# A change to a kernel

A Trainium2 kernel in raw Bass. Each change is traced through the code before it is run; then its result is given, and at the end why.

## The inputs

From the reference program:

~~~python
D_MODEL = 1024
BATCH = 1
SEQ = 512
DEPTH = 1
DEC_BATCH = 8
DEC_SEQ = 8
PAST_LEN = 4096
PAGE_SIZE = 128
H_M = 4
DH_M = D_MODEL // (2 * H_M)
W_M = H_M * DH_M
H_F = 8
DH_F = D_MODEL // (2 * H_F)
W_F = H_F * DH_F
D_MIX = W_M + W_F
N_IN = 4 * W_M + 2 * H_M + 3 * W_F + H_F
D_FF = -(-8 * D_MODEL // (3 * 256)) * 256
CHUNK = 128
Q_BLOCK = 128
FOX_F_BIAS = 4.0
EPS = 1e-6
kernel_name = 'hymba_mlstm_fox_decode_step'
_drawn_inputs = setup_inputs
def setup_inputs(seed: int = 0) -> dict:
    key = jax.random.key(seed)
    ks = jax.random.split(key, 24)
    n_pages = PAST_LEN // PAGE_SIZE
    n_pool = (DEC_BATCH * n_pages * 5) // 4
    nrm = lambda kk, shape, s=1.0: s * jax.random.normal(kk, shape, jnp.float32)
    return {
        'x_prompt': nrm(ks[0], (BATCH, SEQ, D_MODEL)),
        'x_sample': nrm(ks[1], (DEC_BATCH, DEC_SEQ, D_MODEL)),
        'cache_fox_k': nrm(ks[2], (DEPTH, n_pool, PAGE_SIZE, H_F, DH_F)),
        'cache_fox_v': nrm(ks[3], (DEPTH, n_pool, PAGE_SIZE, H_F, DH_F)),
        'cache_fox_logf': jax.nn.log_sigmoid(nrm(ks[4], (DEPTH, n_pool, PAGE_SIZE, H_F)) + FOX_F_BIAS),
        'page_table': jax.random.permutation(ks[5], n_pool)[: DEC_BATCH * n_pages].reshape(DEC_BATCH, n_pages).astype(jnp.int32),
        'state_mlstm_C': nrm(ks[6], (DEPTH, DEC_BATCH, H_M, DH_M, DH_M), 0.5),
        'state_mlstm_n': nrm(ks[7], (DEPTH, DEC_BATCH, H_M, DH_M), 0.5),
        'state_mlstm_m': nrm(ks[8], (DEPTH, DEC_BATCH, H_M)),
        'norm_mix_g': 1.0 + nrm(ks[9], (DEPTH, D_MODEL), 0.01),
        'w_in': nrm(ks[10], (DEPTH, D_MODEL, N_IN), D_MODEL ** -0.5),
        'b_m_igate': nrm(ks[11], (DEPTH, H_M), 0.1),
        'b_m_fgate': jnp.linspace(3.0, 6.0, H_M)[None, :] + nrm(ks[12], (DEPTH, H_M), 0.1),
        'b_f_fgate': FOX_F_BIAS + nrm(ks[13], (DEPTH, H_F), 0.1),
        'mlstm_head_g': 1.0 + nrm(ks[14], (DEPTH, W_M), 0.01),
        'w_out': nrm(ks[15], (DEPTH, D_MIX, D_MODEL), D_MIX ** -0.5),
        'norm_ffn_g': 1.0 + nrm(ks[16], (DEPTH, D_MODEL), 0.01),
        'w_gate': nrm(ks[17], (DEPTH, D_MODEL, D_FF), D_MODEL ** -0.5),
        'w_up': nrm(ks[18], (DEPTH, D_MODEL, D_FF), D_MODEL ** -0.5),
        'w_down': nrm(ks[19], (DEPTH, D_FF, D_MODEL), D_FF ** -0.5),
        'norm_final_g': 1.0 + nrm(ks[20], (D_MODEL,), 0.01),
    }
def setup_inputs(seed=0):
    import zlib
    import numpy as np
    out = dict(_drawn_inputs(seed))
    spreads = {}
    factors = {'cache_fox_logf': 3.644,
     'norm_mix_g': 2.931,
     'mlstm_head_g': 8.0,
     'norm_ffn_g': 8.0,
     'norm_final_g': 5.872}
    for name, (base, spread) in spreads.items():
        noise = np.random.default_rng([zlib.crc32(name.encode()), seed]).standard_normal(out[name].shape)
        drawn = base * np.exp(spread * noise) if base else spread * noise
        out[name] = jnp.asarray(drawn.astype(out[name].dtype))
    for name, factor in factors.items():
        out[name] = (out[name] * factor).astype(out[name].dtype)
    return out
~~~

## The kernel

This version passes the check below. Parts that the changes do not touch are left out, as marked.

~~~python
from contextlib import ExitStack
import numpy as np
import concourse.bass as bass
from concourse import mybir
F32 = mybir.dt.float32
F32R = mybir.dt.float32r
I32 = mybir.dt.int32
ALU = mybir.AluOpType
ACT = mybir.ActivationFunctionType
AX = mybir.AxisListType
P = 128
D = 1024
KT = D // P
SEQ, DB, DS = 512, 8, 8
NS = DB * DS
T = SEQ + NS
TH = T // 2
ST = SEQ // P
HM, DM = 4, 128
HF, DF = 8, 64
NJ = HF // 2
DFF = 2816
FT = DFF // P
PAGES, PAGE = 32, 128
PC = 4
NCH = PAGES // PC
CH = NCH + 1
PAST = PAGES * PAGE
EPS = 1e-6
NEG = -1e30
ROWS_F, ROWS_FF = 32, 64
GR = ROWS_FF + HF
QM, KM, VM, OM, QF, KF, VF = 0, 4, 8, 12, 16, 20, 24
NT_IN = 28
WT = KT * P
WSLOT = 2 * WT
ROUNDS = (12, 10)
U0_OUT = NT_IN
U0_FF = NT_IN + KT
H_AT, X_AT, W_AT = 0, 2 * KT * T, 3 * KT * T
PT_AT = W_AT + 6 * WT
ROWS_AT = PT_AT + NT_IN * T
ACT_AT = W_AT + 6 * WSLOT
STAGE_AT = ACT_AT + 2 * ROUNDS[0] * T
ARENA = STAGE_AT + 2 * T + 448
HALF, OTHER_HALF = range(0, PC // 2), range(PC // 2, PC)
OUT_EARLY = 7
# ... lines 48 to 80 left out
WIDE_COLS = 3 * P + NS + DB + DB * NS + 2 * P + NS
ROW_COLS = HM * P + HF * P + NS + 2 * T
def build(nc, A):
    ctx = ExitStack()
    with ctx:
        def sb(name, shape, dt=F32):
            return ctx.enter_context(nc.sbuf_tensor(name, shape, dt))
        def sem(name):
            return ctx.enter_context(nc.semaphore(name))
        PS = ctx.enter_context(nc.psum_tensor("PS", [P, 8, 512], F32))
# ... lines 91 to 93 left out
        epsc = sb("epsc", [P, 1])
# ... lines 95 to 102 left out
        ones = wide[:, o:o + P]; o += P
# ... lines 104 to 119 left out
        wg = sb("wg", [P, KT, GR])
# ... lines 121 to 145 left out
        def take(words):
            at[0] += words
            assert at[0] <= ARENA, at[0]
            return arena[:, at[0] - words:at[0]]
        def rounded(name, words):
            at[0] += words
            assert at[0] <= ARENA, at[0]
            return nc.alloc_sbuf_tensor_at(name, [P, words], F32R, offset=base + 4 * (at[0] - words))[:, :]
        at[0] = H_AT
        h_hi = rounded("h_hi", KT * T).rearrange("p (k t) -> p k t", k=KT)
        h_lo = rounded("h_lo", KT * T).rearrange("p (k t) -> p k t", k=KT)
# ... lines 157 to 159 left out
        xT = take(KT * T).rearrange("p (k t) -> p k t", k=KT)
        mixT = xT
        at[0] = W_AT
        w_raw_in = [take(WT) for _ in range(2)]
        w_hi_in = [rounded(f"w_hi_in{i}", WT) for i in range(2)]
        w_lo_in = [rounded(f"w_lo_in{i}", WT) for i in range(2)]
        assert at[0] == PT_AT
        PT = take(NT_IN * T).rearrange("p (n t) -> p n t", n=NT_IN)
# ... lines 168 to 174 left out
        sq = take(2 * T).rearrange("p (a t) -> p a t", a=2)
        rb = take(T)
# ... lines 177 to 215 left out
        bias = [take(PAST) for _ in range(2)]
        at[0] = W_AT
        w_raw = [take(WSLOT) for _ in range(2)]
        w_hi = [rounded(f"w_hi{i}", WSLOT) for i in range(2)]
        w_lo = [rounded(f"w_lo{i}", WSLOT) for i in range(2)]
        assert at[0] == ACT_AT
        act_hi = rounded("act_hi", ROUNDS[0] * T).rearrange("p (n t) -> p n t", n=ROUNDS[0])
        act_lo = rounded("act_lo", ROUNDS[0] * T).rearrange("p (n t) -> p n t", n=ROUNDS[0])
        stage = take(2 * T).rearrange("p (a t) -> p a t", a=2)
        bscr = nc.dram_tensor("bias_scratch", [DB, HF, PAST], F32, kind="Internal").ap()
        names = """const_in x_in x_again small_in state_in idx_in lg_in w_in0 w_in1
            k_in0 k_in1 k_in2 k_in3 k_first0 k_first1 k_first2 k_first3
            v_last0 v_last1 v_last2 v_last3 v_in0 v_in1 v_in2 v_in3 bias_in0 bias_in1 bias_out out_dma zeroed
            sq_ready sq_used root_done rinv_done h_ready
# ... lines 230 to 236 left out
            sum_read sum_ready pv_done o_ready ot_done ot_evac
            y_ready y_out passed""".split()
        S = {n: sem(n) for n in names}
        w_in = [S["w_in0"], S["w_in1"]]
        k_in = [S[f"k_in{i}"] for i in range(4)]
        v_in = [S[f"v_in{i}"] for i in range(4)]
        k_first = [S[f"k_first{i}"] for i in range(4)]
        v_last = [S[f"v_last{i}"] for i in range(4)]
        bias_in = [S["bias_in0"], S["bias_in1"]]
        def pair(b):
            return PS[:, b:b + 2, 0:TH]
        def halves(ap):
            return ap.rearrange("p (a t) -> p a t", a=2)
        def stepped(ap, offset, dims):
            return bass.AP(ap.tensor, ap.offset + offset, [ap.ap[0], *dims])
        def hold_here(eng):
            eng.sem_inc(S["passed"], 1)
        def pages(eng, ring, sems, cache, b, c, part=range(PC)):
            hold_here(eng)
            slot = c % 4
            for g in part:
                pg = eng.value_load(ptab[0:1, bass.ds(b * PAGES + c * PC + g, 1)], min_val=0,
                                    max_val=A["npool"] - 1)
                dst = ring[slot][:, g]
                if cache is A["K"]:
                    dst = dst.rearrange("p j k -> p (j k)")
                eng.dma_start(dst, cache[bass.ds(pg, 1), :, :].rearrange("a p n -> p (a n)"))\
                   .then_inc(sems[slot], 16)
        blk = ctx.enter_context(nc.Block())
        @blk.sync
        def _(sp):
            sp.dma_start(xT[:, :, :], A["x"]).then_inc(S["x_in"], 16)
            sp.dma_start(wide[:, :], A["wide"]).then_inc(S["const_in"], 16)
            sp.dma_start(rowc[:, :], A["rows"]).then_inc(S["const_in"], 16)
            sp.dma_start(gains[:, :], A["gains"]).then_inc(S["const_in"], 16)
            sp.dma_start(wg[:, :, :], A["wgate"]).then_inc(S["small_in"], 16)
            sp.dma_start(gbias[:, :], A["gbias"]).then_inc(S["small_in"], 16)
            sp.dma_start(ptab[:, :], A["ptab"]).then_inc(S["small_in"], 16)
            sp.dma_start(mst[:, :], A["m"]).then_inc(S["small_in"], 16)
            sp.dma_start(nst[:, :, :], A["n"]).then_inc(S["small_in"], 16)
            def stream(slots, src, n, words, u0):
                def load(i, s):
                    v = i * 2 + (u0 + s - 1)
                    if not (isinstance(i, int) and v < 1):
                        sp.wait_ge(S["wl_ready"], v)
                    a = src[i * 2 + s] if isinstance(i, int) else \
                        src[bass.ds(i * 2 + s, 1), :, :].rearrange("a p n -> p (a n)")
                    sp.dma_start(slots[s][:, 0:words], a).then_inc(w_in[s], 16)
                for s in range(2):
                    load(0, s)
                with sp.Fori(1, n // 2) as i:
                    for s in range(2):
                        load(i, s)
            stream(w_raw_in, A["win"], NT_IN, WT, 0)
            sp.wait_ge(S["unit_done"], NT_IN)
            sp.dma_start(ctm[:, :, :, :], A["C"]).then_inc(S["state_in"], 16)
            def load_keys(b, c):
                if c >= 4:
                    sp.wait_ge(S["sc_done"], b * CH + c - 3)
                elif not (isinstance(b, int) and b == 0):
                    sp.wait_ge(S["sc_done"], (b - 1) * CH + c + 5)
                pages(sp, kring, k_in, A["K"], b, c, HALF if isinstance(b, int) and b == 0 else range(PC))
            def load_bias(b, par, wait):
                if wait:
                    sp.wait_ge(S["sc_evac"], (b - 1) * CH)
                for h in range(HF):
                    src = bass.AP(bscr.tensor, b * (HF * PAST) + h * PAST, [[0, DS], [1, PAST]])
                    sp.dma_start(bias[par][h * DS:(h + 1) * DS, :], src).then_inc(bias_in[par], 16)
            sp.wait_ge(S["small_in"], 5 * 16)
            sp.wait_ge(S["bias_out"], 8 * 16)
# ... lines 307 to 315 left out
            def batch(b, next_par):
                for c in range(NCH):
                    load_keys(b, c)
                    if c == 3 and next_par is not None:
                        load_bias(b + 1, next_par, True)
# ... lines 321 to 326 left out
            for c in range(NCH):
                sp.wait_ge(S["pv_done"], (DB - 1) * CH + c - 3 if c >= 4 else (DB - 2) * CH + c + 5)
                pages(sp, vring, v_last, A["V"], DB - 1, c, OTHER_HALF)
            sp.wait_ge(S["pv_done"], DB * CH)
            stream(w_raw, A["wout"], KT, WT, U0_OUT)
            sp.wait_ge(S["mixed"], KT)
            sp.dma_start(xT[:, :, :], A["x"]).then_inc(S["x_again"], 16)
            u0 = U0_FF
            for r, n in enumerate(ROUNDS):
                stream(w_raw, A[f"wgu{r}"], n, 2 * WT, u0)
                stream(w_raw, A[f"wdown{r}"], KT, n * P, u0 + n)
                u0 += n + KT
            sp.wait_ge(S["y_ready"], KT)
            sp.dma_start(A["o_y"], y[:, :, :]).then_inc(S["y_out"], 16)
            sp.wait_ge(S["y_out"], 16)
        @blk.gpsimd
        def _(pool):
            nc.gpsimd.memset(epsc[:, :], EPS).then_inc(S["zeroed"], 1)
            nc.gpsimd.memset(ca[:, :], 0.0).then_inc(S["zeroed"], 1)
            nc.gpsimd.memset(qbd[:, :, :, :], 0.0).then_inc(S["zeroed"], 1)
            pool.dma_start(pidx[:, :], A["pidx"]).then_inc(S["idx_in"], 16)
            pool.wait_ge(S["idx_in"], 16)
            pool.wait_ge(S["nh_ready"], KT)
            for half in range(2):
                nc.gpsimd.indirect_dma_start(
                    lg[:, half, :, :].rearrange("p h k -> p (h k)"), None, A["logf"],
                    bass.IndirectOffsetOnAxis(ap=pidx[:, half:half + 1], axis=0)).then_inc(S["lg_in"], 16)
            def split_low(i, s, raw, hi, lo, words, u0):
                u = i * 2 + (u0 + s)
                pool.wait_ge(S["wh_ready"], u + 1)
                nc.gpsimd.tensor_tensor(lo[s][:, 0:words], raw[s][:, 0:words], hi[s][:, 0:words].bitcast(F32),
                                        ALU.subtract).then_inc(S["wl_ready"], 1)
            def split_lows(n, raw, hi, lo, words, u0):
                with pool.Fori(0, n // 2) as i:
                    for s in range(2):
                        split_low(i, s, raw, hi, lo, words, u0)
            split_lows(NT_IN, w_raw_in, w_hi_in, w_lo_in, WT, 0)
            pool.wait_ge(S["page_done"], 1)
            for b in range(DB):
                pool.dma_start(bscr[b].rearrange("h (g k) -> g h k", g=PAGES),
# ... lines 367 to 369 left out
            pool.dma_start(A["o_m"], mout[:, :]).then_inc(S["out_dma"], 16)
            pool.wait_ge(S["tile_evac"], NT_IN)
            pool.dma_start(A["o_kf"], PT[:, KF:KF + NJ, :]).then_inc(S["out_dma"], 16)
            pool.dma_start(A["o_vf"], PT[:, VF:VF + NJ, :]).then_inc(S["out_dma"], 16)
# ... lines 374 to 379 left out
            def queries(b, par):
                if not (isinstance(b, int) and b < 2):
                    pool.wait_ge(S["sc_done"], (b - 1) * CH)
                for p2 in range(2):
                    rows = slice(p2 * DF, p2 * DF + DF)
                    dst = stepped(qbd[rows, par, :, :], p2 * DS, [[NS + 2 * DS, NJ], [1, DS]])
                    nc.gpsimd.tensor_copy(dst, qf_new[rows, :, bass.ds(b * DS, DS)]).then_inc(S["q_ready"], 1)
# ... lines 387 to 396 left out
            def batch(b, par):
                for c in range(NCH):
                    if c >= 4:
                        pool.wait_ge(S["pv_done"], b * CH + c - 3)
                    elif not (isinstance(b, int) and b == 0):
                        pool.wait_ge(S["pv_done"], (b - 1) * CH + c + 5)
                    pages(pool, vring, v_in, A["V"], b, c, HALF if isinstance(b, int) and b == DB - 1 else range(PC))
                    if c == 2 and par is not None:
                        queries(b + 2, par)
# ... lines 406 to 419 left out
        def _(act):
            a = nc.scalar
            def root(n):
                act.wait_ge(S["sq_used"], KT * (n + 1))
                a.activation(halves(rb[:, :]), pair(0), ACT.Sqrt, bias=epsc[:, 0:1], scale=1.0 / D)\
                    .then_inc(S["root_done"], 1)
            act.wait_ge(S["zeroed"], 2)
            root(0)
            def split_high(u, s, raw, hi, words, first=False):
                act.wait_ge(w_in[s], (u - s) * 8 + 16)
                if not first:
                    act.wait_ge(S["unit_done"], u - 1)
                    act.wait_ge(S["wl_ready"], u - 1)
                a.copy(hi[s][:, 0:words], raw[s][:, 0:words]).then_inc(S["wh_ready"], 1)
            def normalised(n):
                for kt in range(KT):
                    act.wait_ge(S["nh_ready"], n * KT + kt + 1)
                    a.copy(h_hi[:, kt, :], sq[:, kt % 2, :]).then_inc(S["nhi_ready"], 1)
            split_high(0, 0, w_raw_in, w_hi_in, WT, True)
            split_high(1, 1, w_raw_in, w_hi_in, WT, True)
# ... lines 440 to 444 left out
            def projected(i, ahead):
                for t in range(4):
                    u = i * 4 + t
                    if t < ahead:
                        split_high(u + 2, t % 2, w_raw_in, w_hi_in, WT)
                    act.wait_ge(S["unit_done"], u + 1)
                    dst = PT[:, bass.ds(u, 1), :].rearrange("p a (g t) -> p (a g) t", g=2)
                    a.copy(dst, pair(2 * t)).then_inc(S["tile_evac"], 1)
# ... lines 453 to 455 left out
            act.wait_ge(S["tile_evac"], NT_IN)
# ... lines 457 to 501 left out
            def fox_biases(h):
                act.wait_ge(S["fb_done"], h + 1)
                if h:
                    act.wait_ge(S["f_max"], ST * h)
                a.copy(ncb, PS[:, 0, :]).then_inc(S["fb_evac"], 1)
# ... lines 507 to 574 left out
            def split_highs(n, words, u0):
                with act.Fori(0, n // 2) as i:
                    for s in range(2):
                        split_high(i * 2 + (u0 + s), s, w_raw, w_hi, words)
# ... lines 579 to 585 left out
                def hidden(i, ahead, u0=u0, f0=f0):
                    for t in range(2):
                        m = i * 2 + t
                        if ahead:
                            split_high(m + (u0 + 2), t, w_raw, w_hi, 2 * WT)
                        act.wait_ge(S["gate_done"], m + (f0 + 1))
                        if not (f0 == 0 and isinstance(i, int) and i == 0):
                            act.wait_ge(S["act_done"], m + (f0 - 1))
                        a.activation(halves(stage[:, t, :]), pair(4 * t), ACT.Silu).then_inc(S["silu_done"], 1)
                        act.wait_ge(S["act_ready"], m + (f0 + 1))
                        a.copy(act_hi[:, bass.ds(m, 1), :].rearrange("p a t -> p (a t)"), stage[:, t, :])\
                            .then_inc(S["act_hi_done"], 1)
# ... lines 598 to 608 left out
        @blk.vector
        def _(dve):
            v = nc.vector
            def norm(n, highs):
                for kt in range(KT):
                    u = n * KT + kt
                    if u >= 2:
                        dve.wait_ge(S["sq_used"], u - 1)
                    v.tensor_tensor(sq[:, kt % 2, :], xT[:, kt, :], xT[:, kt, :], ALU.mult)\
                        .then_inc(S["sq_ready"], 1)
                dve.wait_ge(S["root_done"], n + 1)
                v.reciprocal(rb, rb).then_inc(S["rinv_done"], 1)
                dve.wait_ge(S["rinv_done"], n + 1)
                def scaled(kt, out, done):
                    v.scalar_tensor_tensor(out=out, in0=xT[:, kt, :],
                                           scalar=gains[:, n * KT + kt:n * KT + kt + 1],
                                           in1=rb, op0=ALU.mult, op1=ALU.mult).then_inc(S[done], 1)
                def low_half(kt):
                    dve.wait_ge(S["nhi_ready"], highs + kt + 1)
                    v.tensor_tensor(h_lo[:, kt, :], sq[:, kt % 2, :], h_hi[:, kt, :].bitcast(F32), ALU.subtract)\
                        .then_inc(S["h_ready"], 1)
                if n == 2:
                    for kt in range(KT):
                        scaled(kt, y[:, kt, :], "y_ready")
                    return
                for kt in range(KT):
                    if kt >= 2:
                        low_half(kt - 2)
                        dve.wait_ge(S["h_ready"], n * KT + kt - 1)
                        if n == 0:
                            dve.wait_ge(S["wg_used"], kt - 1)
                    scaled(kt, sq[:, kt % 2, :], "nh_ready")
                low_half(KT - 2)
                low_half(KT - 1)
            dve.wait_ge(S["x_in"], 16)
            dve.wait_ge(S["const_in"], 3 * 16)
            norm(0, 0)
            st = [0]
            def step(ins):
                st[0] += 1
                ins.then_inc(S["gate_step"], 1)
                dve.wait_ge(S["gate_step"], st[0])
            dve.wait_ge(S["small_in"], 5 * 16)
            dve.wait_ge(S["wg_used"], KT)
            v.tensor_scalar(halves(gx), PS[0:GR, 6:8, 0:TH], gbias[:, 0:1], None, ALU.add)\
                .then_inc(S["gate_evac"], 1)
# ... lines 655 to 705 left out
            dve.wait_ge(S["tile_evac"], NT_IN)
# ... lines 707 to 720 left out
            R = ROWS_F + HM
# ... lines 722 to 735 left out
            def mstep(ins):
                mdv[0] += 1
                ins.then_inc(S["mdv"], 1)
                dve.wait_ge(S["mdv"], mdv[0])
            def weigh(h, i):
                n = h * (ST + 1) + i
                rows, w = (P, SEQ - i * P) if i < ST else (NS, NS)
                dve.wait_ge(S["me_ready"], n + 1)
                dve.wait_ge(S["ms_done"], n + 1)
                if n >= 2:
                    dve.wait_ge(S["mnd_done"], n - 1)
                v.tensor_tensor(mstt[0:rows, n % 2, 0:w], PS[0:rows, 4 + n % 2, 0:w], me[0:rows, n % 2, 0:w],
                                ALU.mult).then_inc(S["mst_ready"], 1)
# ... lines 749 to 800 left out
            def fstep(ins):
                fd[0] += 1
                ins.then_inc(S["f_dve"], 1)
                dve.wait_ge(S["f_dve"], fd[0])
# ... lines 805 to 850 left out
            def low_values(b, c):
                for g in (0, 2):
                    dve.wait_ge(S["vh_ready"], b * (2 * NCH) + (2 * c + g // 2 + 2))
                    v.tensor_tensor(v_lo[c % 4][:, g:g + 2, :], vring[c % 4][:, g:g + 2, :],
                                    v_hi[c % 2][:, g:g + 2, :].bitcast(F32), ALU.subtract)\
                        .then_inc(S["vl_ready"], 1)
            def low_probs(b, c):
                rows, g = (P, PC) if c < NCH else (NS, 1)
                dve.wait_ge(S["ph_ready"], b * CH + c + 1)
                v.tensor_tensor(p_t[c % 3][0:rows, 0:g, NS:2 * NS],
                                PS[0:rows, 3 + c % 3, 0:g * NS].rearrange("p (g c) -> p g c", g=g),
                                p_t[c % 3][0:rows, 0:g, 0:NS].bitcast(F32), ALU.subtract)\
                    .then_inc(S["pl_ready"], 1)
# ... lines 864 to 907 left out
            for kt in range(KT):
                dve.wait_ge(S["nhi_ready"], KT + kt + 1)
                v.tensor_tensor(h_lo[:, kt, :], mixT[:, kt, :], h_hi[:, kt, :].bitcast(F32), ALU.subtract)\
                    .then_inc(S["mixed"], 1)
            def residual(per, u0):
                with dve.Fori(0, KT // per) as i:
                    for t in range(per):
                        dve.wait_ge(S["unit_done"], i * per + (u0 + t + 1))
                        dst = xT[:, bass.ds(i * per + t, 1), :].rearrange("p a (g t) -> p (a g) t", g=2)
                        v.tensor_tensor(dst, pair(2 * t), dst, ALU.add).then_inc(S["tile_evac"], 1)
            dve.wait_ge(S["x_again"], 16)
            residual(4, U0_OUT)
            dve.wait_ge(S["tile_evac"], U0_FF)
            norm(1, 2 * KT)
            u0, f0 = U0_FF, 0
            for n in ROUNDS:
                with dve.Fori(0, n // 2) as i:
                    for t in range(2):
                        m = i * 2 + t
                        dve.wait_ge(S["unit_done"], m + (u0 + 1))
                        dve.wait_ge(S["silu_done"], m + (f0 + 1))
                        v.tensor_tensor(halves(stage[:, t, :]), pair(4 * t + 2), halves(stage[:, t, :]), ALU.mult)\
                            .then_inc(S["act_ready"], 1)
                        dve.wait_ge(S["act_hi_done"], m + (f0 + 1))
                        v.tensor_tensor(act_lo[:, bass.ds(m, 1), :].rearrange("p a t -> p (a t)"), stage[:, t, :],
                                        act_hi[:, bass.ds(m, 1), :].rearrange("p a t -> p (a t)").bitcast(F32),
                                        ALU.subtract).then_inc(S["act_done"], 1)
                residual(2, u0 + n)
                u0 += n + KT
                f0 += n
            dve.wait_ge(S["tile_evac"], U0_FF + 2 * KT)
            norm(2, 3 * KT)
        @blk.tensor
        def _(pe):
            mm = nc.tensor.matmul
            def ssq(n):
                for kt in range(KT):
                    pe.wait_ge(S["sq_ready"], n * KT + kt + 1)
                    for g in range(2):
                        last = mm(PS[:, g, 0:TH], ones, sq[:, kt % 2, g * TH:(g + 1) * TH],
                                  start=(kt == 0), stop=(kt == KT - 1))
                    last.then_inc(S["sq_used"], 1)
            def product(bk, hi, lo, x_hi, x_lo, kts):
                for kt in range(kts):
                    for n, (w, x) in enumerate(((hi, x_hi), (hi, x_lo), (lo, x_hi))):
                        for g in range(2):
                            last = mm(PS[:, bk + g, 0:TH], w(kt), x[:, kt, g * TH:(g + 1) * TH],
                                      start=(kt == 0 and n == 0), stop=(kt == kts - 1 and n == 2))
                return last
            def weight_tile(ring, s, n, kts):
                w = ring[s][:, n * kts * P:(n + 1) * kts * P].rearrange("p (k c) -> p k c", k=kts)
                return lambda kt: w[:, kt, :]
            pe.wait_ge(S["const_in"], 3 * 16)
            ssq(0)
            pe.wait_ge(S["small_in"], 5 * 16)
            for kt in range(KT):
                pe.wait_ge(S["nh_ready"], kt + 1)
                for g in range(2):
                    last = mm(PS[0:GR, 6 + g, 0:TH], wg[:, kt, :], sq[:, kt % 2, g * TH:(g + 1) * TH],
                              start=(kt == 0), stop=(kt == KT - 1))
                last.then_inc(S["wg_used"], 1)
            def tiles4(i, hi, lo, u0, first=False):
                for t in range(4):
                    u = i * 4 + (u0 + t)
                    pe.wait_ge(S["wl_ready"], u + 1)
                    if not first:
                        pe.wait_ge(S["tile_evac"], u - 3)
                    elif t == 3:
                        pe.wait_ge(S["gate_evac"], 1)
                    product(2 * t, weight_tile(hi, t % 2, 0, KT), weight_tile(lo, t % 2, 0, KT), h_hi, h_lo, KT)\
                        .then_inc(S["unit_done"], 1)
            pe.wait_ge(S["root_done"], 1)
            pe.wait_ge(S["h_ready"], KT)
            tiles4(0, w_hi_in, w_lo_in, 0, True)
            with pe.Fori(1, NT_IN // 4) as i:
                tiles4(i, w_hi_in, w_lo_in, 0)
            pe.wait_ge(S["tile_evac"], NT_IN)
            pe.wait_ge(S["page_step"], 2)
            mm(PS[:, 5, 0:2 * HF], suffix, pgs[:, :, :].rearrange("p a h -> p (a h)"), start=True, stop=True)\
                .then_inc(S["page_sum"], 1)
            pe.wait_ge(S["qk_scaled"], 2)
            for n in range(3 * (ST + 1)):
# ... lines 990 to 993 left out
                for c in range(4):
                    last = nc.tensor.transpose(PS[0:w, n % 4, c * P:(c + 1) * P], PT[:, t0 + c, i * P:i * P + w],
                                               ident)
                last.then_inc(S["nat_done"], 1)
            R = ROWS_F + HM
            pe.wait_ge(S["rows_act"], 1)
# ... lines 1000 to 1023 left out
                def logits(i):
                    n = h * (ST + 1) + i
                    if i >= 2:
                        pe.wait_ge(S["mst_ready"], n - 1)
                    rows = P if i < ST else NS
                    end = SEQ if i < ST else T
                    mm(PS[0:rows, 4 + n % 2, 0:end - i * P], PT[:, KM + h, i * P:i * P + rows],
                       PT[:, QM + h, i * P:end], start=True, stop=True).then_inc(S["ms_done"], 1)
                def outputs(i):
                    n = h * (ST + 1) + i
                    pe.wait_ge(S["mst_ready"], n + 1)
                    if i < ST:
                        mm(PS[:, 6, i * P:SEQ], vnat[:, i, hc], mstt[:, n % 2, 0:SEQ - i * P],
                           start=(i == 0), stop=(i == ST - 1))
                        mm(PS[:, 7, i * P:SEQ], ones, mstt[:, n % 2, 0:SEQ - i * P],
                           start=(i == 0), stop=(i == ST - 1)).then_inc(S["mnd_done"], 1)
                    else:
                        mm(PS[:, 0, 0:NS], vnat[0:NS, ST, hc], mstt[0:NS, n % 2, 0:NS], start=True, stop=True)
                        mm(PS[:, 1, 0:NS], ones[0:NS, :], mstt[0:NS, n % 2, 0:NS], start=True, stop=True)\
                            .then_inc(S["mnd_done"], 1)
# ... lines 1044 to 1072 left out
            def fox_scores(h):
                rows = slice((h % 2) * DF, (h % 2) * DF + DF)
                if h:
                    pe.wait_ge(S["fb_evac"], h)
                mm(PS[:, 0, :], sel8[:, h * P:(h + 1) * P], ncf[:, 0:SEQ], start=True, stop=True)\
                    .then_inc(S["fb_done"], 1)
                for i in range(ST):
                    if h:
                        pe.wait_ge(S["f_max"], (h - 1) * ST + i + 1)
                    mm(PS[:, 1 + i, 0:(i + 1) * P], PT[rows, QF + h // 2, i * P:(i + 1) * P],
                       PT[rows, KF + h // 2, 0:(i + 1) * P], start=True, stop=True).then_inc(S["fs_done"], 1)
            def fox_outputs(h):
                def turn(j):
                    n = h * ST + j
                    if n >= 2:
                        pe.wait_ge(S["ft_evac"], n - 1)
                    for t in range(j, ST):
                        last = nc.tensor.transpose(PS[:, 5 + j % 2, t * P:(t + 1) * P], pp[:, t, j * P:(j + 1) * P],
                                                   ident)
                    last.then_inc(S["ft_done"], 1)
                def weigh_values(j):
                    pe.wait_ge(S["ft_evac"], h * ST + j + 1)
                    mm(PS[0:DF, 7, j * P:SEQ], fnat[:, j, h * DF:(h + 1) * DF], pts[:, j % 2, j * P:SEQ],
                       start=(j == 0), stop=(j == ST - 1)).then_inc(S["fo_done"], 1)
# ... lines 1097 to 1131 left out
            def turn_probs(b, c):
                pe.wait_ge(S["p_ready"], b * CH + c + 1)
                if not (isinstance(b, int) and b == 0 and c < 3):
                    pe.wait_ge(S["pl_ready"], b * CH + c - 2)
                hold_here(pe)
                for g in range(PC if c < NCH else 1):
                    w = P if c < NCH else NS
                    last = nc.tensor.transpose(PS[0:w, 3 + c % 3, g * NS:(g + 1) * NS],
                                               probs[0:NS, c % 3, g * P:g * P + w], ident[0:NS, 0:NS])
                last.then_inc(S["pt_done"], 1)
# ... lines 1142 to 1155 left out
            def turn_out(b):
                pe.wait_ge(S["o_ready"], b + 1)
                if not (isinstance(b, int) and b == 0):
                    pe.wait_ge(S["ot_evac"], 2 * b)
                for j in range(NJ):
                    last = mm(PS[:, 7, j * NS:(j + 1) * NS], osb[:, j * P:(j + 1) * P], fold, start=True, stop=True)
                last.then_inc(S["ot_done"], 1)
            def sample(b, par, qk, pv, ot):
                for c in range(CH + 2):
                    if qk and c < CH:
                        keys_by_queries(b, par, c)
                    if ot and c == 1:
                        turn_out(b - 2)
                    if pv and 1 <= c <= CH:
                        turn_probs(b - 1, c - 1)
                    if pv and c >= 2:
                        values(b - 1, c - 2)
# ... lines 1173 to 1179 left out
            turn_out(DB - 1)
            pe.wait_ge(S["ot_evac"], 2 * DB)
            pe.wait_ge(S["mixed"], KT)
            with pe.Fori(0, KT // 4) as i:
                tiles4(i, w_hi, w_lo, U0_OUT)
            ssq(1)
            pe.wait_ge(S["h_ready"], 2 * KT)
            u0, f0, down0 = U0_FF, 0, U0_FF
            for n in ROUNDS:
                def hidden(i, u0=u0, f0=f0):
                    for s in range(2):
                        pe.wait_ge(S["wl_ready"], i * 2 + (u0 + s + 1))
                        if f0 or not isinstance(i, int):
                            pe.wait_ge(S["act_ready"], i * 2 + (f0 + s - 1))
                        product(4 * s, weight_tile(w_hi, s, 0, KT), weight_tile(w_lo, s, 0, KT), h_hi, h_lo, KT)\
                            .then_inc(S["gate_done"], 1)
                        product(4 * s + 2, weight_tile(w_hi, s, 1, KT), weight_tile(w_lo, s, 1, KT), h_hi, h_lo, KT)\
                            .then_inc(S["unit_done"], 1)
                pe.wait_ge(S["tile_evac"], down0)
                hidden(0)
                with pe.Fori(1, n // 2) as i:
                    hidden(i)
                f0 += n
                pe.wait_ge(S["act_done"], f0)
                with pe.Fori(0, KT // 2) as i:
                    for s in range(2):
                        pe.wait_ge(S["wl_ready"], i * 2 + (u0 + n + s + 1))
                        pe.wait_ge(S["tile_evac"], i * 2 + (down0 + s - 1))
                        product(2 * s, weight_tile(w_hi, s, 0, n), weight_tile(w_lo, s, 0, n), act_hi, act_lo, n)\
                            .then_inc(S["unit_done"], 1)
                u0 += n + KT
                down0 += KT
            ssq(2)
def kernel(**inputs):
    import concourse.bacc as bacc
    from concourse.bass_utils import run_bass_kernel_spmd
    f = {k: np.asarray(v) for k, v in inputs.items()}
    def tiles(w):
        return w.reshape(w.shape[0] // P, P, w.shape[1]).transpose(1, 0, 2)
    def units(w, width):
        k, n = w.shape
        return w.reshape(k // P, P, n // width, width).transpose(2, 1, 0, 3).reshape(n // width, P, -1)
    w_in = f["w_in"][0]
    g0, f0 = 4 * HM * DM, 4 * HM * DM + 2 * HM
# ... lines 1224 to 1257 left out
    first = 0
# ... lines 1259 to 1268 left out
    A = {k: nc.dram_tensor("in_" + k, a.shape, mybir.dt.from_np(a.dtype), kind="ExternalInput").ap()
         for k, a in arrays.items()}
    for k, s in outs.items():
        A[k] = nc.dram_tensor(k, s, F32, kind="ExternalOutput").ap()
# ... lines 1273 to 1275 left out
    def tokens(a):
        a = a.transpose(2, 1, 0).reshape(T, -1)
        return a[:SEQ], a[SEQ:].reshape(DB, DS, -1)
# ... lines 1279 to 1290 left out
~~~

## The check

Each version is built for the chip and then run in the instruction-level simulator with its race detector on. The run must end, and the outputs must be finite and agree with the reference within bounds. A version can fail by a data race, a semaphore race, a deadlock, NaN or inf, wrong values, a read of memory that it has not written, or a refusal by the build. The simulator fills memory that was never written with NaN and refuses most reads of bytes that still belong to an earlier tile. The race detector takes semaphore waits and drains, with what follows from them, as order. Queue order serves between TensorE's matmuls and transposes, except in the row-tile case below; on another engine it does not order a compute instruction's write after an earlier compute instruction's read, whatever the distance. It also counts as data races, when nothing orders them, two engines on one PSUM bank and 32-partition quadrant, reads included; two matmuls from different row tiles of one tiling mode into one bank and quadrant; and two Pool instructions in which different Q7 cores both read or both write the same 16 partitions, the cores being counted from each operand's start partition. A wait on an engine's compute instruction covers its earlier compute instructions. Most reads of SBUF or PSUM bytes last written under another tensor's name are refused, padding included.

## Change 1, to the kernel above

~~~diff
--- before.py
+++ after.py
@@ -223,7 +223,7 @@
         act_lo = rounded("act_lo", ROUNDS[0] * T).rearrange("p (n t) -> p n t", n=ROUNDS[0])
         stage = take(2 * T).rearrange("p (a t) -> p a t", a=2)
         bscr = nc.dram_tensor("bias_scratch", [DB, HF, PAST], F32, kind="Internal").ap()
-        names = """const_in x_in x_again small_in state_in idx_in lg_in w_in0 w_in1
+        names = """const_in x_in0 x_in1 x_in2 x_in3 x_again small_in state_in idx_in lg_in w_in0 w_in1
             k_in0 k_in1 k_in2 k_in3 k_first0 k_first1 k_first2 k_first3
             v_last0 v_last1 v_last2 v_last3 v_in0 v_in1 v_in2 v_in3 bias_in0 bias_in1 bias_out out_dma zeroed
             sq_ready sq_used root_done rinv_done h_ready
@@ -237,6 +237,7 @@
             sum_read sum_ready pv_done o_ready ot_done ot_evac
             y_ready y_out passed""".split()
         S = {n: sem(n) for n in names}
+        x_in = [S[f"x_in{i}"] for i in range(4)]
         w_in = [S["w_in0"], S["w_in1"]]
         k_in = [S[f"k_in{i}"] for i in range(4)]
         v_in = [S[f"v_in{i}"] for i in range(4)]
@@ -265,7 +266,8 @@
         blk = ctx.enter_context(nc.Block())
         @blk.sync
         def _(sp):
-            sp.dma_start(xT[:, :, :], A["x"]).then_inc(S["x_in"], 16)
+            for i in range(4):
+                sp.dma_start(xT[:, 2 * i:2 * i + 2, :], A["x"][:, 2 * i:2 * i + 2, :]).then_inc(x_in[i], 16)
             sp.dma_start(wide[:, :], A["wide"]).then_inc(S["const_in"], 16)
             sp.dma_start(rowc[:, :], A["rows"]).then_inc(S["const_in"], 16)
             sp.dma_start(gains[:, :], A["gains"]).then_inc(S["const_in"], 16)
@@ -336,9 +338,10 @@
                 stream(w_raw, A[f"wgu{r}"], n, 2 * WT, u0)
                 stream(w_raw, A[f"wdown{r}"], KT, n * P, u0 + n)
                 u0 += n + KT
-            sp.wait_ge(S["y_ready"], KT)
-            sp.dma_start(A["o_y"], y[:, :, :]).then_inc(S["y_out"], 16)
-            sp.wait_ge(S["y_out"], 16)
+            for kt in range(KT):
+                sp.wait_ge(S["y_ready"], kt + 1)
+                sp.dma_start(A["o_y"][:, kt, :], y[:, kt, :]).then_inc(S["y_out"], 16)
+            sp.wait_ge(S["y_out"], KT * 16)
         @blk.gpsimd
         def _(pool):
             nc.gpsimd.memset(epsc[:, :], EPS).then_inc(S["zeroed"], 1)
@@ -421,7 +424,7 @@
             a = nc.scalar
             def root(n):
                 act.wait_ge(S["sq_used"], KT * (n + 1))
-                a.activation(halves(rb[:, :]), pair(0), ACT.Sqrt, bias=epsc[:, 0:1], scale=1.0 / D)\
+                a.activation(halves(rb[:, :]), pair(4), ACT.Sqrt, bias=epsc[:, 0:1], scale=1.0 / D)\
                     .then_inc(S["root_done"], 1)
             act.wait_ge(S["zeroed"], 2)
             root(0)
@@ -609,13 +612,12 @@
         @blk.vector
         def _(dve):
             v = nc.vector
+            def square(kt, u, t):
+                if not (isinstance(u, int) and u < 2):
+                    dve.wait_ge(S["sq_used"], u - 1)
+                x_tile = xT[:, bass.ds(kt, 1), :].rearrange("p a t -> p (a t)")
+                v.tensor_tensor(stage[:, t, :], x_tile, x_tile, ALU.mult).then_inc(S["sq_ready"], 1)
             def norm(n, highs):
-                for kt in range(KT):
-                    u = n * KT + kt
-                    if u >= 2:
-                        dve.wait_ge(S["sq_used"], u - 1)
-                    v.tensor_tensor(sq[:, kt % 2, :], xT[:, kt, :], xT[:, kt, :], ALU.mult)\
-                        .then_inc(S["sq_ready"], 1)
                 dve.wait_ge(S["root_done"], n + 1)
                 v.reciprocal(rb, rb).then_inc(S["rinv_done"], 1)
                 dve.wait_ge(S["rinv_done"], n + 1)
@@ -640,7 +642,10 @@
                     scaled(kt, sq[:, kt % 2, :], "nh_ready")
                 low_half(KT - 2)
                 low_half(KT - 1)
-            dve.wait_ge(S["x_in"], 16)
+            for kt in range(KT):
+                if kt % 2 == 0:
+                    dve.wait_ge(x_in[kt // 2], 16)
+                square(kt, kt, kt % 2)
             dve.wait_ge(S["const_in"], 3 * 16)
             norm(0, 0)
             st = [0]
@@ -909,18 +914,21 @@
                 dve.wait_ge(S["nhi_ready"], KT + kt + 1)
                 v.tensor_tensor(h_lo[:, kt, :], mixT[:, kt, :], h_hi[:, kt, :].bitcast(F32), ALU.subtract)\
                     .then_inc(S["mixed"], 1)
-            def residual(per, u0):
-                with dve.Fori(0, KT // per) as i:
-                    for t in range(per):
-                        dve.wait_ge(S["unit_done"], i * per + (u0 + t + 1))
-                        dst = xT[:, bass.ds(i * per + t, 1), :].rearrange("p a (g t) -> p (a g) t", g=2)
+            def residual(u0, evacuated, squares=None):
+                with dve.Fori(0, KT // 2) as i:
+                    for t in range(2):
+                        dve.wait_ge(S["unit_done"], i * 2 + (u0 + t + 1))
+                        dst = xT[:, bass.ds(i * 2 + t, 1), :].rearrange("p a (g t) -> p (a g) t", g=2)
                         v.tensor_tensor(dst, pair(2 * t), dst, ALU.add).then_inc(S["tile_evac"], 1)
+                        if squares is not None:
+                            dve.wait_ge(S["tile_evac"], i * 2 + (evacuated + t + 1))
+                            square(i * 2 + t, i * 2 + (squares * KT + t), t)
             dve.wait_ge(S["x_again"], 16)
-            residual(4, U0_OUT)
+            residual(U0_OUT, U0_OUT, squares=1)
             dve.wait_ge(S["tile_evac"], U0_FF)
             norm(1, 2 * KT)
             u0, f0 = U0_FF, 0
-            for n in ROUNDS:
+            for r, n in enumerate(ROUNDS):
                 with dve.Fori(0, n // 2) as i:
                     for t in range(2):
                         m = i * 2 + t
@@ -932,7 +940,7 @@
                         v.tensor_tensor(act_lo[:, bass.ds(m, 1), :].rearrange("p a t -> p (a t)"), stage[:, t, :],
                                         act_hi[:, bass.ds(m, 1), :].rearrange("p a t -> p (a t)").bitcast(F32),
                                         ALU.subtract).then_inc(S["act_done"], 1)
-                residual(2, u0 + n)
+                residual(u0 + n, U0_FF + r * KT, squares=2 if n == ROUNDS[-1] else None)
                 u0 += n + KT
                 f0 += n
             dve.wait_ge(S["tile_evac"], U0_FF + 2 * KT)
@@ -940,47 +948,58 @@
         @blk.tensor
         def _(pe):
             mm = nc.tensor.matmul
-            def ssq(n):
-                for kt in range(KT):
-                    pe.wait_ge(S["sq_ready"], n * KT + kt + 1)
+            def ssq(n, kt, t):
+                pe.wait_ge(S["sq_ready"], kt + (n * KT + 1))
+                for g in range(2):
+                    last = mm(PS[:, 4 + g, 0:TH], ones, stage[:, t, g * TH:(g + 1) * TH],
+                              start=(isinstance(kt, int) and kt == 0), stop=(isinstance(kt, int) and kt == KT - 1))
+                last.then_inc(S["sq_used"], 1)
+            def product_step(bk, hi, lo, x_hi, x_lo, kt, kts):
+                for n, (w, x) in enumerate(((hi, x_hi), (hi, x_lo), (lo, x_hi))):
                     for g in range(2):
-                        last = mm(PS[:, g, 0:TH], ones, sq[:, kt % 2, g * TH:(g + 1) * TH],
-                                  start=(kt == 0), stop=(kt == KT - 1))
-                    last.then_inc(S["sq_used"], 1)
+                        last = mm(PS[:, bk + g, 0:TH], w(kt), x[:, kt, g * TH:(g + 1) * TH],
+                                  start=(kt == 0 and n == 0), stop=(kt == kts - 1 and n == 2))
+                return last
             def product(bk, hi, lo, x_hi, x_lo, kts):
                 for kt in range(kts):
-                    for n, (w, x) in enumerate(((hi, x_hi), (hi, x_lo), (lo, x_hi))):
-                        for g in range(2):
-                            last = mm(PS[:, bk + g, 0:TH], w(kt), x[:, kt, g * TH:(g + 1) * TH],
-                                      start=(kt == 0 and n == 0), stop=(kt == kts - 1 and n == 2))
+                    last = product_step(bk, hi, lo, x_hi, x_lo, kt, kts)
                 return last
             def weight_tile(ring, s, n, kts):
                 w = ring[s][:, n * kts * P:(n + 1) * kts * P].rearrange("p (k c) -> p k c", k=kts)
                 return lambda kt: w[:, kt, :]
             pe.wait_ge(S["const_in"], 3 * 16)
-            ssq(0)
+            for kt in range(KT):
+                ssq(0, kt, kt % 2)
             pe.wait_ge(S["small_in"], 5 * 16)
-            for kt in range(KT):
-                pe.wait_ge(S["nh_ready"], kt + 1)
-                for g in range(2):
-                    last = mm(PS[0:GR, 6 + g, 0:TH], wg[:, kt, :], sq[:, kt % 2, g * TH:(g + 1) * TH],
-                              start=(kt == 0), stop=(kt == KT - 1))
-                last.then_inc(S["wg_used"], 1)
-            def tiles4(i, hi, lo, u0, first=False):
-                for t in range(4):
-                    u = i * 4 + (u0 + t)
+            for kt in range(KT + 2):
+                if kt < KT:
+                    pe.wait_ge(S["nh_ready"], kt + 1)
+                    for g in range(2):
+                        last = mm(PS[0:GR, 6 + g, 0:TH], wg[:, kt, :], sq[:, kt % 2, g * TH:(g + 1) * TH],
+                                  start=(kt == 0), stop=(kt == KT - 1))
+                    last.then_inc(S["wg_used"], 1)
+                if kt >= 2:
+                    if kt == 2:
+                        pe.wait_ge(S["wl_ready"], 2)
+                    pe.wait_ge(S["h_ready"], kt - 1)
+                    for t in range(2):
+                        last = product_step(2 * t, weight_tile(w_hi_in, t, 0, KT), weight_tile(w_lo_in, t, 0, KT),
+                                            h_hi, h_lo, kt - 2, KT)
+                        if kt - 2 == KT - 1:
+                            last.then_inc(S["unit_done"], 1)
+            def projected(i, first=False):
+                for t in range(2 if first else 0, 4):
+                    u = i * 4 + t
                     pe.wait_ge(S["wl_ready"], u + 1)
                     if not first:
                         pe.wait_ge(S["tile_evac"], u - 3)
                     elif t == 3:
                         pe.wait_ge(S["gate_evac"], 1)
-                    product(2 * t, weight_tile(hi, t % 2, 0, KT), weight_tile(lo, t % 2, 0, KT), h_hi, h_lo, KT)\
-                        .then_inc(S["unit_done"], 1)
-            pe.wait_ge(S["root_done"], 1)
-            pe.wait_ge(S["h_ready"], KT)
-            tiles4(0, w_hi_in, w_lo_in, 0, True)
+                    product(2 * t, weight_tile(w_hi_in, t % 2, 0, KT), weight_tile(w_lo_in, t % 2, 0, KT),
+                            h_hi, h_lo, KT).then_inc(S["unit_done"], 1)
+            projected(0, True)
             with pe.Fori(1, NT_IN // 4) as i:
-                tiles4(i, w_hi_in, w_lo_in, 0)
+                projected(i)
             pe.wait_ge(S["tile_evac"], NT_IN)
             pe.wait_ge(S["page_step"], 2)
             mm(PS[:, 5, 0:2 * HF], suffix, pgs[:, :, :].rearrange("p a h -> p (a h)"), start=True, stop=True)\
@@ -1180,36 +1199,46 @@
             turn_out(DB - 1)
             pe.wait_ge(S["ot_evac"], 2 * DB)
             pe.wait_ge(S["mixed"], KT)
-            with pe.Fori(0, KT // 4) as i:
-                tiles4(i, w_hi, w_lo, U0_OUT)
-            ssq(1)
-            pe.wait_ge(S["h_ready"], 2 * KT)
+            def model_tiles(u0, evacuated, x_hi, x_lo, kts, squares=None):
+                def two(i):
+                    for s in range(2):
+                        pe.wait_ge(S["wl_ready"], i * 2 + (u0 + s + 1))
+                        pe.wait_ge(S["tile_evac"], i * 2 + (evacuated + s - 1))
+                        product(2 * s, weight_tile(w_hi, s, 0, kts), weight_tile(w_lo, s, 0, kts), x_hi, x_lo, kts)\
+                            .then_inc(S["unit_done"], 1)
+                        if squares is not None and not (isinstance(i, int) and s == 0):
+                            ssq(squares, i * 2 + (s - 1), 1 - s)
+                two(0)
+                with pe.Fori(1, KT // 2) as i:
+                    two(i)
+                if squares is not None:
+                    ssq(squares, KT - 1, 1)
+            model_tiles(U0_OUT, U0_OUT, h_hi, h_lo, KT, squares=1)
             u0, f0, down0 = U0_FF, 0, U0_FF
             for n in ROUNDS:
                 def hidden(i, u0=u0, f0=f0):
                     for s in range(2):
+                        first = f0 == 0 and isinstance(i, int)
                         pe.wait_ge(S["wl_ready"], i * 2 + (u0 + s + 1))
-                        if f0 or not isinstance(i, int):
+                        if not first:
                             pe.wait_ge(S["act_ready"], i * 2 + (f0 + s - 1))
-                        product(4 * s, weight_tile(w_hi, s, 0, KT), weight_tile(w_lo, s, 0, KT), h_hi, h_lo, KT)\
-                            .then_inc(S["gate_done"], 1)
-                        product(4 * s + 2, weight_tile(w_hi, s, 1, KT), weight_tile(w_lo, s, 1, KT), h_hi, h_lo, KT)\
-                            .then_inc(S["unit_done"], 1)
+                        for kt in range(KT):
+                            if first and s == 0:
+                                pe.wait_ge(S["h_ready"], KT + kt + 1)
+                            for t in range(2):
+                                last = product_step(4 * s + 2 * t, weight_tile(w_hi, s, t, KT),
+                                                    weight_tile(w_lo, s, t, KT), h_hi, h_lo, kt, KT)
+                                if kt == KT - 1:
+                                    last.then_inc(S[("gate_done", "unit_done")[t]], 1)
                 pe.wait_ge(S["tile_evac"], down0)
                 hidden(0)
                 with pe.Fori(1, n // 2) as i:
                     hidden(i)
                 f0 += n
                 pe.wait_ge(S["act_done"], f0)
-                with pe.Fori(0, KT // 2) as i:
-                    for s in range(2):
-                        pe.wait_ge(S["wl_ready"], i * 2 + (u0 + n + s + 1))
-                        pe.wait_ge(S["tile_evac"], i * 2 + (down0 + s - 1))
-                        product(2 * s, weight_tile(w_hi, s, 0, n), weight_tile(w_lo, s, 0, n), act_hi, act_lo, n)\
-                            .then_inc(S["unit_done"], 1)
+                model_tiles(u0 + n, down0, act_hi, act_lo, n, squares=2 if n == ROUNDS[-1] else None)
                 u0 += n + KT
                 down0 += KT
-            ssq(2)
 def kernel(**inputs):
     import concourse.bacc as bacc
     from concourse.bass_utils import run_bass_kernel_spmd
~~~

### Trace

1. Hunks, in order.
 a. Names: `x_in` becomes `x_in0..3`, with list `x_in`.
 b. SP: the x load is split into four DMAs of two k-tiles each.
 c. SP tail: `o_y` leaves in eight DMAs on `y_out`, with a wait for `KT * 16`.
 d. ACT `root`: reads `pair(4)` (banks 4, 5) instead of banks 0, 1.
 e. DVE: `square` writes `stage` instead of `sq`. `norm` loses its squaring loop, and the start squares by pairs after `x_in`.
 f. DVE `residual`: two tiles per trip, optional squares, new arguments.
 g. PE: `ssq` is per tile and targets banks 4, 5. `product_step` is factored out. The first two projection tiles (banks 0-3) are interleaved with the gate matmuls (banks 6, 7). `projected` replaces `tiles4`.
 h. PE: `model_tiles` with trailing squares, and the first `hidden` tile waits on `h_ready` per k-tile.

2. x load. DMA i writes `xT[:, 2i:2i+2, :]` and increments its own `x_in[i]` by 16. DVE at kt = 0, 2, 4, 6 waits `dve.wait_ge(x_in[kt // 2], 16)` before squaring kt and kt+1. No semaphore is shared by DMAs in flight, so each wait is for one full count. The later `norm(0, 0)` reads all of `xT` after all four waits.

3. y store. `wait_ge(S["y_ready"], kt + 1)` precedes the DMA of `y[:, kt, :]`. Eight DMAs share `y_out`, but the only wait is for 128, their full sum, so no partial count can satisfy it early.

4. Squares, n = 0. `square(0,0,0)` and `square(1,1,1)` have no wait. Square 2 waits `sq_used >= 1`, and square 7 waits `sq_used >= 6`, the reader of `stage[:, 1]` at kt = 5. PE waits `sq_ready >= kt+1`, uses start at 0 and stop at 7, and increments `sq_used` to 8. Both `stage` and `sq` come from `take`, the same arena name and dtype. STAGE_AT is 13824 + 12288 + 13824 = 39936, and 1152 words end at 41088, inside ARENA 41536. The exact place of `sq` is partly left out. Would an overlap with `sq` or `rb` matter? Their first writes follow `sq_used >= 8`, through `root_done` for DVE, so the stage readers have finished.

5. Banks 4, 5 at n = 0. ACT reads them after `sq_used >= 8`. The next PE writer is `projected(0, True)` at t = 2. PE has by then waited on `nh_ready`, which DVE increments only after `root_done`. The bank handover is ordered.

6. The interleaved loop on PE. Trips kt = 0 and 1: wait `nh_ready` 1 and 2, gate matmuls, `wg_used` = 1, 2. Trip kt = 2: wait `nh_ready >= 3`, gate matmul, `wg_used` = 3, then the new `pe.wait_ge(S["wl_ready"], 2)`. Who supplies those two increments, and what do they need?
 `wl_ready` is incremented in Pool's `split_low`. Pool runs that in `split_lows(NT_IN, ...)`, and earlier in the same stream stands `pool.wait_ge(S["nh_ready"], KT)`, followed by the two indirect DMAs. So both increments need `nh_ready >= 8`.

7. Can `nh_ready` reach 8 while PE stands there? DVE `norm(0, 0)`, unchanged, does for kt >= 2: `low_half(kt - 2)`, `wait_ge(S["h_ready"], n * KT + kt - 1)`, and for n == 0 `wait_ge(S["wg_used"], kt - 1)`, then `scaled`.
 - kt = 0, 1: no wait, `nh_ready` = 2.
 - kt = 2: `wg_used >= 1`, met; `nh_ready` = 3.
 - kt = 3: `wg_used >= 2`, met; `nh_ready` = 4.
 - kt = 4: `wg_used >= 3`, met by PE's third gate matmul; `nh_ready` = 5.
 - kt = 5: `wg_used >= 4`. PE increments to 4 only on trip kt = 3, which comes after the `wl_ready` wait.
 `nh_ready` stays at 5, Pool wants 8, PE wants `wl_ready` 2, and DVE wants `wg_used` 4. The cycle is closed.

8. Could another event break it? `scaled` is the source of `nh_ready`, and Pool runs its stream in order, with the `nh_ready` wait ahead of every `split_low`. The printed Pool lines from the memsets to `split_lows` are contiguous and hold no earlier split. A hidden extra `wl_ready` increment would also upset the counted waits, such as SP's `v = i * 2 + (u0 + s - 1)`, which tie that count to Pool's units. The old code had no such cycle: its gate loop ran all eight trips with only `nh_ready` waits, reached `wg_used` = 8, and asked for `wl_ready` only in `tiles4`. Engine speed does not matter, because the counts are fixed.

9. Does a fault come earlier than the stop? Up to there PE writes banks 4, 5 (squares) and 6, 7 (gates), ACT reads 4, 5 after its wait, and DVE touches SBUF only. ACT's first two `split_high` calls wait `w_in[s] >= 16`, fed by SP's initial loads. `h_hi` copies wait for `nh_ready`, and DVE `low_half` waits for `nhi_ready`. `epsc` is covered by `zeroed >= 2`: the Trainium skill's GPSIMD page warns that Pool cores do not wait for each other, but completion semaphores cover all cores, and that wait is unchanged. Operands are legal: `stage` is SBUF fp32, and outputs are 288 columns of one bank.

10. Remaining places, briefly. `model_tiles` at U0_OUT: trip 0 gives `ssq(1, 0, 0)` after tile 1. Trip 1, s = 0 gives kt = 1 with stage half 1, s = 1 gives kt = 2 with half 0, and the tail gives kt = 7. Inside `Fori`, start and stop are false, which suits kt 1..6. DVE square u = 8 waits `sq_used >= 7`, and u = 15 waits 14, matching the two-slot ring. DVE needs `unit_done` for tile k+2 before its residual, and PE needs `tile_evac` only for tile k, so no cycle appears there. First `hidden`: banks 4, 5 at s = 1 follow the per-k `h_ready` waits of s = 0, hence `root_done`.

11. Weighing. The later hunks hold together on the printed lines. The interleaved first projection does not: PE waits for low weight halves that Pool makes only after all eight normalised tiles, and DVE can produce only five until PE moves on. This is met on every schedule, before any output. The forecast is a hang near the start of the kernel, with no race or value fault seen ahead of it.

Verdict before the run: it deadlocks (chance of passing: 2 in 100).

### Result

The version deadlocked.

~~~text
DeadlockException: Deadlock detected!
simulate(): machine quiescent with 14 timeline(s) still parked — deadlock:
  Core 0: PL waits for DVE, DVE waits for PE, PE waits for PL.
  The program has branches, so an instruction said to be still to come may never run.
  Core 0: PL is stuck at I-3655 (RegisterMove, just before kernel.py:354): nh_ready (Sem156) is 5 and must be >= 8. DVE I-8170 (TensorScalarPtr, kernel.py:625) would add 1, but DVE is stuck at it; 10 more instructions would add to it.
  Core 0: DVE is stuck at I-
~~~

## Trying a fix

Steps 6 and 7 found it. The message's `nh_ready` of 5, needing 8, is Pool's wait ahead of `split_low`; DVE at line 625 is the stuck `scaled`. The report is cut before PE's line. Pool must supply units 0 and 1 earlier, keeping the gathers' wait.

~~~diff
--- before.py
+++ after.py
@@ -350,4 +350,11 @@
             pool.dma_start(pidx[:, :], A["pidx"]).then_inc(S["idx_in"], 16)
             pool.wait_ge(S["idx_in"], 16)
+            def split_low(i, s, raw, hi, lo, words, u0):
+                u = i * 2 + (u0 + s)
+                pool.wait_ge(S["wh_ready"], u + 1)
+                nc.gpsimd.tensor_tensor(lo[s][:, 0:words], raw[s][:, 0:words], hi[s][:, 0:words].bitcast(F32),
+                                        ALU.subtract).then_inc(S["wl_ready"], 1)
+            for s in range(2):
+                split_low(0, s, w_raw_in, w_hi_in, w_lo_in, WT, 0)
             pool.wait_ge(S["nh_ready"], KT)
             for half in range(2):
@@ -355,14 +362,9 @@
                     lg[:, half, :, :].rearrange("p h k -> p (h k)"), None, A["logf"],
                     bass.IndirectOffsetOnAxis(ap=pidx[:, half:half + 1], axis=0)).then_inc(S["lg_in"], 16)
-            def split_low(i, s, raw, hi, lo, words, u0):
-                u = i * 2 + (u0 + s)
-                pool.wait_ge(S["wh_ready"], u + 1)
-                nc.gpsimd.tensor_tensor(lo[s][:, 0:words], raw[s][:, 0:words], hi[s][:, 0:words].bitcast(F32),
-                                        ALU.subtract).then_inc(S["wl_ready"], 1)
-            def split_lows(n, raw, hi, lo, words, u0):
-                with pool.Fori(0, n // 2) as i:
+            def split_lows(n, raw, hi, lo, words, u0, start=0):
+                with pool.Fori(start, n // 2) as i:
                     for s in range(2):
                         split_low(i, s, raw, hi, lo, words, u0)
-            split_lows(NT_IN, w_raw_in, w_hi_in, w_lo_in, WT, 0)
+            split_lows(NT_IN, w_raw_in, w_hi_in, w_lo_in, WT, 0, 1)
             pool.wait_ge(S["page_done"], 1)
             for b in range(DB):
~~~

Units 0 and 1 need only `wh_ready` 2, which ACT gives after `root(0)` and the two unconditional loads. PE then passes `wl_ready` 2 and DVE reaches `nh_ready` 8. The loop starts at 1, so `wl_ready` still totals 28 there, and the gathers keep their wait. The remaining risk is a later fault that the hang hid, in left-out arena overlaps or in the new square and bank hand-overs; the printed counts close. Chance of passing: 77 in 100.

The patched version deadlocked.

~~~text
DeadlockException: Deadlock detected!
simulate(): machine quiescent with 14 timeline(s) still parked — deadlock:
  Core 0: SP waits for PL, PL waits for ACT, ACT waits for PE, PE waits for DVE, DVE waits for SP.
  The program has branches, so an instruction said to be still to come may never run.
  Core 0: SP is stuck at I-14081 (FusedRegOps, just before kernel.py:286): wl_ready (Sem155) is 32 and must be >= 33. PL I-6989 (TensorTensor, kernel.py:355) adds 1 on each pass of its loop, and PL is stuck in that loop at I-6989; 9 more instructions would add to it.
  Core 0: PL is stuck at I-6989 (TensorTensor, kernel.py:355): wh_ready (Sem154) is 32 and must be >= 33. ACT I-7872 (TensorCopy, kernel.py:438) adds 1 on each pass of its loop, and ACT is stuck in that loop at I-7871; 17 more instructions would add to it.
[cut]
~~~

### A second try, on top of the first

The first fault is gone: `wl_ready` has reached 32, past the 28 input units. A second one shows that it hid. SP, at 32 of 33, wants to load unit 34 of `wout`. Pool's 32 is `wh_ready`, waiting for ACT's split of unit 32, which needs `unit_done` 31. The message is cut before PE and DVE. By the code, PE finishes units 28 and 29 (`unit_done` 30); unit 30 waits for `tile_evac` 29. DVE would give that in `residual`, behind `x_again`, whose DMA SP issues only after the whole stream. The old four-tile window reached `unit_done` 32, enough for the last load; `model_tiles` has two. The reload can be issued within the stream. After its first two loads is safe: unit 30's split needs `unit_done` 29, and PE starts only after `mixed`.

~~~diff
--- before.py
+++ after.py
@@ -277,5 +277,5 @@
             sp.dma_start(mst[:, :], A["m"]).then_inc(S["small_in"], 16)
             sp.dma_start(nst[:, :, :], A["n"]).then_inc(S["small_in"], 16)
-            def stream(slots, src, n, words, u0):
+            def stream(slots, src, n, words, u0, again=False):
                 def load(i, s):
                     v = i * 2 + (u0 + s - 1)
@@ -287,4 +287,7 @@
                 for s in range(2):
                     load(0, s)
+                if again:
+                    sp.wait_ge(S["mixed"], KT)
+                    sp.dma_start(xT[:, :, :], A["x"]).then_inc(S["x_again"], 16)
                 with sp.Fori(1, n // 2) as i:
                     for s in range(2):
@@ -331,7 +334,5 @@
                 pages(sp, vring, v_last, A["V"], DB - 1, c, OTHER_HALF)
             sp.wait_ge(S["pv_done"], DB * CH)
-            stream(w_raw, A["wout"], KT, WT, U0_OUT)
-            sp.wait_ge(S["mixed"], KT)
-            sp.dma_start(xT[:, :, :], A["x"]).then_inc(S["x_again"], 16)
+            stream(w_raw, A["wout"], KT, WT, U0_OUT, True)
             u0 = U0_FF
             for r, n in enumerate(ROUNDS):
~~~

`x_again` then needs only `mixed` 8, so DVE can evacuate tile 0 and PE can pass `tile_evac` 29. The DMA keeps its guard, since `mixed` follows every read of `mixT`. The first two loads still precede the wait. Squares, evacuation and `ssq` counts close on the printed lines. What remains is a value fault or race in left-out code that both hangs hid. Chance of passing: 80 in 100.

The patched version passed the check.

The runs confirm both cycles: each try removed one, and the last version passed, though not on a chip. The patch cures them. It gives up the chance of loading units 30 and 31 before `mixed`, and puts the log gathers behind two splits. The first forecast's "the printed counts close" was false: the second cycle stood in printed lines. In the second cause PE stands earlier, at `ssq(1, 0, 0)`.

## Why change 1 failed

The rule comes from the code: each engine's stream takes its waits in order, so counts that need each other never rise. Before the change, all eight gate trips preceded any `wl_ready` wait on PE, and four tiles could finish before the first residual. The second rule: a tile window must cover what the stream ahead of `x_again` needs. A chip would hang too; the Trainium skill's page on debugging hangs lists unsatisfiable semaphore waits as a cause.

The trace in hindsight. The verdict was right, and steps 6 and 7 decided it.

Step 10 is false: "so no cycle appears there". After tile 1 PE waits for `sq_ready` >= 9 in `ssq(1, 0, 0)`, and tile 2 would next wait for `tile_evac` >= 29. Both come from DVE, which first waits for `x_again`, and SP issued that only after the whole `wout` stream. Step 11's "The later hunks hold together" falls with it.

Step 4's left-out `sq` placement did not carry the verdict.

To carry over. When a consumer loop is merged or its PSUM ring shortened from four tiles to two, follow every new or earlier wait back through all the engines and the DMA queue that feed it, and check what each of those streams waits for first.
